# A change to a kernel

A Trainium2 kernel in raw Bass. Each change is traced through the code before it is run; then its result is given, and at the end why.

## The inputs

From the reference program:

~~~python
D_MODEL = 1024
BATCH = 1
SEQ = 1024
DEPTH = 2
DEC_BATCH = 1
DEC_SEQ = 1024
PAST_LEN = 128
N_GROUPS = 4
GROUP_W = D_MODEL // N_GROUPS
HEAD_DIM = 64
CONV_A_W = 3
MLA_HEADS = GROUP_W // HEAD_DIM
MLA_NOPE = 64
MLA_ROPE = 32
MLA_V = GROUP_W // MLA_HEADS
MLA_Q_RANK = 3 * D_MODEL // 16
MLA_KV_RANK = D_MODEL // 8
ROPE_THETA = 10000.0
CONV_C_W = 31
SWA_HEADS = GROUP_W // HEAD_DIM
SWA_KV_HEADS = 2
SWA_G = SWA_HEADS // SWA_KV_HEADS
WINDOW = 128
BLOCK = 128
N_BUCKETS = 32
MAX_DIST = 128
EPS = 1e-6
NEG = -1e30
IN_SIZES = (
    GROUP_W, GROUP_W, GROUP_W, GROUP_W,
    MLA_Q_RANK, MLA_KV_RANK, MLA_ROPE, GROUP_W,
    GROUP_W, GROUP_W, GROUP_W,
    SWA_HEADS * HEAD_DIM, SWA_KV_HEADS * HEAD_DIM,
    SWA_KV_HEADS * HEAD_DIM, GROUP_W,
)
IN_WIDTH = sum(IN_SIZES)
kernel_name = "hybrid_parallel_group_encoder"
_drawn_inputs = setup_inputs
def setup_inputs(seed: int = 0) -> dict:
    key = jax.random.key(seed)
    ks = jax.random.split(key, 20)
    f = jnp.float32
    nrm = lambda k, shape, sc: jax.random.normal(k, shape, f) * sc
    return {
        "x_prompt": jax.random.normal(ks[0], (BATCH, SEQ, D_MODEL), f),
        "x_sample": jax.random.normal(ks[1], (DEC_BATCH, DEC_SEQ, D_MODEL), f),
        "g_pre": 1.0 + nrm(ks[2], (DEPTH, D_MODEL), 0.01),
        "g_post": 1.0 + nrm(ks[3], (DEPTH, D_MODEL), 0.01),
        "w_in": nrm(ks[4], (DEPTH, D_MODEL, IN_WIDTH), D_MODEL ** -0.5),
        "w_out": nrm(ks[5], (DEPTH, N_GROUPS * GROUP_W, D_MODEL), (N_GROUPS * GROUP_W) ** -0.5),
        "conv_a_w": nrm(ks[6], (DEPTH, CONV_A_W, GROUP_W), CONV_A_W ** -0.5),
        "conv_a_b": nrm(ks[7], (DEPTH, GROUP_W), 0.01),
        "mla_g_q": 1.0 + nrm(ks[8], (DEPTH, MLA_Q_RANK), 0.01),
        "mla_w_q_up": nrm(ks[9], (DEPTH, MLA_Q_RANK, MLA_HEADS * (MLA_NOPE + MLA_ROPE)), MLA_Q_RANK ** -0.5),
        "mla_g_kv": 1.0 + nrm(ks[10], (DEPTH, MLA_KV_RANK), 0.01),
        "mla_w_kv_up": nrm(ks[11], (DEPTH, MLA_KV_RANK, MLA_HEADS * (MLA_NOPE + MLA_V)), MLA_KV_RANK ** -0.5),
        "conf_w_dw": nrm(ks[12], (DEPTH, CONV_C_W, GROUP_W), CONV_C_W ** -0.5),
        "conf_b_dw": nrm(ks[13], (DEPTH, GROUP_W), 0.01),
        "conf_ln_g": 1.0 + nrm(ks[14], (DEPTH, GROUP_W), 0.01),
        "conf_ln_b": nrm(ks[15], (DEPTH, GROUP_W), 0.01),
        "conf_w_pw": nrm(ks[16], (DEPTH, GROUP_W, GROUP_W), GROUP_W ** -0.5),
        "swa_sink": nrm(ks[17], (DEPTH, SWA_HEADS), 0.5),
        "rel_bias": nrm(ks[18], (N_BUCKETS, SWA_HEADS), 0.5),
    }
def setup_inputs(seed=0):
    import zlib
    import numpy as np
    out = dict(_drawn_inputs(seed))
    spreads = {}
    factors = {'g_post': 5.161,
     'conv_a_b': 5.527,
     'mla_g_q': 8.0,
     'mla_g_kv': 8.0,
     'conf_b_dw': 4.748,
     'conf_ln_g': 7.963,
     'conf_ln_b': 8.0,
     'swa_sink': 64.0}
    for name, (base, spread) in spreads.items():
        noise = np.random.default_rng([zlib.crc32(name.encode()), seed]).standard_normal(out[name].shape)
        drawn = base * np.exp(spread * noise) if base else spread * noise
        out[name] = __import__('jax').numpy.asarray(drawn.astype(out[name].dtype))
    for name, factor in factors.items():
        out[name] = (out[name] * factor).astype(out[name].dtype)
    return out
~~~

## The kernel

This version passes the check below. Parts that the changes do not touch are left out, as marked.

~~~python
import math
from contextlib import ExitStack
import numpy as np
import concourse.bass as bass
from concourse import mybir
F32 = mybir.dt.float32
F32R = mybir.dt.float32r
ACT = mybir.ActivationFunctionType
ALU = mybir.AluOpType
AX = mybir.AxisListType
P = 128
D = 1024
T = 1024
L = 2
S = 2
KD = D // P
NT = T // P
HALF = 512
GW = D // 4
HD = 64
HEADS = GW // HD
NOPE, ROPE = 64, 32
QR, KVR = 3 * D // 16, D // 8
# ... lines 24 to 29 left out
B_SCALE = (NOPE + ROPE) ** -0.5
D_SCALE = HD ** -0.5
CHUNKS = ["dq0", "dq1", "dk", "dv", "dg0", "dg1",
          "cvb0", "cva0", "cvb1", "cva1", "cg0", "cg1",
          "ac0", "ah0", "ab0", "ag0", "ac1", "ah1", "ab1", "ag1",
# ... lines 35 to 41 stand in the diff
RAW = CHUNKS[:16] + ["w_pw"] + CHUNKS[16:] + ["w_q", "w_kv"] + [f"w_out{k}" for k in range(KD)]
POS = {name: n for n, name in enumerate(RAW)}
RAWS = 3
STATS = 3
XS = 4
XP = 2
TH = ["dg0", "dg1", "cvb0", "cvb1", "cg0", "cg1", "ag0", "ag1", "bg0", "cz0", "cz1", "bg1"]
TH = {name: n + 1 for n, name in enumerate(TH)}
# ... lines 50 to 52 left out
P_CB = P_CW + 2 * TAPS_C
P_LG, P_LB = P_CB + 2, P_CB + 4
P_GQ, P_GKV = P_CB + 6, P_CB + 8
P_SINK = P_GKV + 1
# ... lines 57 to 62 stand in the diff
        self.eng, self.sem, self.n = eng, sem, 0
    def add(self, ins):
        self.n += 1
        ins.then_inc(self.sem, 1)
        return self.n
    def wait(self, n=None):
        n = self.n if n is None else n
        if n > 0:
            self.eng.wait_ge(self.sem, n)
def build(nc, x, w_in, w_out, w_q, w_kv, w_pw, par, g_pre, g_post, rel_bias, onehot, band, rope, y):
    with ExitStack() as ctx:
# ... lines 74 to 80 left out
        def at(name, shape, dt, addr):
            return nc.alloc_sbuf_tensor_at(name, shape, dt, offset=addr)
        def sem(name):
            return ctx.enter_context(nc.semaphore(name))
        r_big = region(64)
# ... lines 86 to 94 left out
        r_g = region(4)
        r_pw = region(4)
        r_small = region(3)
        r_xp = region(4 * XP)
        r_gpre = region(4)
        K = 1024
        hT = at("hT", [P, 2, KD, T], F32R, r_big)
# ... lines 102 to 108 stand in the diff
        Vb = at("Vb", [P, NT, HEADS, 2, HD], F32R, r_big)
        PTb = at("PTb", [P, 2, 2, NT, 256], F32R, r_big + 16 * K)
        Pb = at("Pb", [P, 2, T], F32, r_big + 48 * K)
        qrF = at("qrF", [P, 2, T], F32, r_big + 48 * K)
        qrR = at("qrR", [P, 2, T], F32R, r_big + 56 * K)
        cat = at("cat", [P, KD, T], F32, r_cat)
        stat = at("stat", [P, STATS, 2, KD, P], F32R, r_stat)
        catR = at("catR", [P, 2, 2, KD, P], F32R, r_stat)
        qlR = at("qlR", [P, 2, 2, T], F32R, r_stat)
        kvR = at("kvR", [P, 2, T], F32R, r_stat + 16 * K)
# ... lines 119 to 126 left out
        Qo = at("Qo", [P, 2, T], F32R, r_x)
        Ko = at("Ko", [P, 2, T], F32R, r_x + 8 * K)
# ... lines 129 to 131 left out
        rbc = at("rbc", [P, T], F32, r_u)
        krt = at("krt", [P, T], F32, r_u + 4 * K)
        kF2 = at("kF2", [P, T], F32, r_stat + 16 * K)
        qF2 = at("qF2", [P, T], F32, r_stat)
        rawD = at("rawD", [P, 4, T], F32, r_d)
        Qe = at("Qe", [P, 2, T], F32R, r_d)
        Ke = at("Ke", [P, 2, T], F32R, r_d + 8 * K)
        rawB = at("rawB", [P, 3, T], F32, r_b)
# ... lines 140 to 142 left out
        ropeT = at("ropeT", [P, 2, T], F32, r_rope)
# ... lines 144 to 151 left out
        ident = sm("ident", P)
        ones = sm("ones", 2)
        expo = sm("expo", NT)
        parT = sm("parT", P_N)
# ... lines 156 to 183 left out
        ps = ctx.enter_context(nc.psum_tensor("ps", [P, 8, 512], F32))
        vec_dram = nc.dram_tensor("bias_by_distance", (HEADS, P, 512), F32, kind="Internal")
        p_ld, p_st, p_rd, p_id, p_mm, p_bv = (sem(n) for n in ("p_ld", "p_st", "p_rd", "p_id", "p_mm", "p_bv"))
        with nc.Block() as block:
# ... lines 188 to 196 left out
            def _(sp):
# ... lines 198 to 206 left out
                for n in range(XP):
                    sp.dma_start(xp[:, n, :], x[0, n * P:(n + 1) * P, :]).then_inc(p_rd, 16)
                sp.dma_start(gpre[:, :], g_pre[0:1].broadcast_to([P, D])).then_inc(p_rd, 16)
                for i in range(RAWS):
                    sp.dma_start(raw[:, i, :], w_in[0, i]).then_inc(p_rd, 16)
                sp.dma_start(parT[:, :], par[0]).then_inc(p_rd, 16)
                sp.wait_ge(p_rd, 16 * (2 + XP + 1 + RAWS + 1))
            @block.tensor
            def _(pe):
                pe.wait_ge(p_ld, 48)
                pe.matmul(ps[0:HEADS, 0, :], rb[:, :], oh[:, :], start=True, stop=True).then_inc(p_mm, 1)
            @block.vector
            def _(dve):
                dve.wait_ge(p_mm, 1)
# ... lines 221 to 227 stand in the diff
                 "chi2 clo2 o_mm osq_ok ovar_ok ors_ok o1_ok o2_ok "
                 "free0 free1").split()
# ... lines 230 to 233 left out
        per_pass = list(q.values()) + x_ld + y_st + w_ld
        read_by = {"dv_t": ("vd_lo", 1), "bv0": ("vb_lo", NT // 2), "bv1": ("vb_lo", NT)}
# ... lines 236 to 252 left out
        def free_at(name):
            s_, value = read_by[name]
            return q[s_], value
        def pair(c):
            return ps[:, 2 * (c % 2):2 * (c % 2) + 2, :].rearrange("p b n -> p (b n)")
        def chunk_ps(name):
            return pair(C[name])
# ... lines 260 to 262 left out
        DU = [(n, kv) for n in range(NT) for kv in range(2)]
        CONV_STEPS = {C["cg0"] + i: t for i, t in enumerate(
            np.array_split(np.arange(TAPS_C), C["bq0"] - C["cg0"]))}
        with nc.Fori(0, L) as layer:
          with nc.Fori(0, S) as seq:
            with nc.Block() as block:
                @block.sync
                def _(sp):
# ... lines 271 to 291 left out
                    def load_raw(name):
# ... lines 293 to 295 left out
                        dst = raw[:, i % RAWS, :]
                        if name in CHUNKS:
                            src = w_in[lay, C[name]].rearrange("o p n -> (o p) n")
                        elif name == "w_pw":
                            dst, src = dst[:, 0:2 * GW], w_pw[lay].rearrange("o p n -> (o p) n")
                        elif name == "w_q":
                            src = w_q[lay].rearrange("o p n -> (o p) n")
                        elif name == "w_kv":
                            dst, src = dst[:, 0:512], w_kv[lay].rearrange("o p n -> (o p) n")
# ... lines 305 to 307 left out
                        sp.dma_start(dst, src).then_inc(w_ld[i % RAWS], 16)
                    with sp.If(layer < 1):
                        load_norm(x)
                    with sp.Else():
# ... lines 312 to 317 stand in the diff
                            if n < XS:
                                sp.wait_ge(q["bs_mm"], NB)
                            else:
                                sp.wait_ge(y_st[n % XS], 16)
# ... lines 322 to 324 left out
                    def store(n):
                        sp.wait_ge(q["o2_ok"], n + 1)
                        sp.dma_start(y[sq_, n * P:(n + 1) * P, :].rearrange("o p d -> (o p) d"),
                                     xs[:, n % XS, :]).then_inc(y_st[n % XS], 16)
                    sp.wait_ge(q["wlo"], len(RAW))
# ... lines 330 to 345 left out
                def _(pe):
# ... lines 347 to 357 left out
                    def wait_pair(c):
                        if c >= 2:
                            pe.wait_ge(*free_at(by_number[c - 2]))
# ... lines 361 to 394 left out
                    for name in CHUNKS:
# ... lines 396 to 399 left out
                        if name == "bq1":
                            pe.wait_ge(q["mcol_ok"], 1)
                            spread(bank45, mcol).then_inc(q["st_cp"], 1)
                            pe.wait_ge(q["bsq_ok"], 1)
                            column_sums(7, 0, [aC]).then_inc(q["st_b"], 1)
                        if name == "bkv":
                            pe.wait_ge(q["xsq_ok"], 2)
                            column_sums(6, 16, [uC[:, 0, 0:T], uC[:, 1, 0:T]]).then_inc(q["st_cp"], 1)
                            pe.wait_ge(q["bsq_ok"], 2)
                            pe.wait_ge(q["bstat_ok"], 1)
                            column_sums(7, NT, [aC[0:QR - P]]).then_inc(q["st_b"], 1)
                        if name == "bg0":
                            pe.wait_ge(q["crs_ok"], 1)
                            spread(bank45, crs).then_inc(q["st_cp"], 1)
# ... lines 414 to 419 stand in the diff
                        wait_pair(c)
                        for j in range(2):
                            for a, b in three:
                                z = (cHi, cLo)[b]
                                for h in range(2):
                                    last = mm(ps[:, 2 * (c % 2) + h, :], wpR[:, a, j, m * P:(m + 1) * P],
                                              z[:, j, h * HALF:(h + 1) * HALF],
                                              start=(j == 0 and (a, b) == (0, 0)),
                                              stop=(j == 1 and (a, b) == (1, 0)))
                        last.then_inc(q["ch_done"], 1)
# ... lines 430 to 452 stand in the diff
                        n, kv = DU[u]
                        _, nk, _ = keys(n)
# ... lines 455 to 459 left out
                        for b in range(nk):
                            for g in range(2):
                                last = tr(bank45[:, (2 * b + g) * P:(2 * b + g + 1) * P],
                                          Pd[:, u % 2, g, b * P:(b + 1) * P], ident[:, :])
                        last.then_inc(q["dt_mm"], 1)
                    def d_out(n):
# ... lines 466 to 471 stand in the diff
                            for g in range(2):
                                tr(ps[:, 6 + kv, (2 + g) * P:(3 + g) * P],
                                   drc[:, 2 * u + g:2 * u + g + 1].broadcast_to([P, P]), ident[:, :])
                        for kv in range(2):
                            pe.wait_ge(q["dpt_lo"], 2 * n + kv + 1)
                            for b in range(nk):
                                for part in range(2):
                                    last = mm(ps[:, 6 + kv, 0:2 * P], Vd[:, k0 + b, kv, :, :],
# ... lines 480 to 488 stand in the diff
                            d_scores(i)
                        if 1 <= i <= NU:
# ... lines 491 to 493 left out
                    pe.wait_ge(q["wlo"], POS["w_kv"] + 1)
                    for c, t0 in (("bv0", 0), ("bv1", NT // 2)):
                        pe.wait_ge(q["ds_ok"], NU)
                        wait_pair(C[c])
                        for i in range(NT // 2):
                            for a, b in three:
                                last = mm(chunk_ps(c)[:, i * GW:(i + 1) * GW],
# ... lines 501 to 503 left out
                    def q_up(banks, col):
                        for kt, rows in ((0, P), (1, QR - P)):
                            for a, b in three:
                                for h in range(2):
                                    last = mm(banks[:, h * HALF:(h + 1) * HALF], wup[0:rows, a, kt, col:col + P],
# ... lines 509 to 521 left out
                        q_up(chunk_ps(name), col).then_inc(q["ch_done"], 1)
# ... lines 523 to 587 left out
                    for n in range(NT):
# ... lines 589 to 591 left out
                        for k in range(KD):
                            if n == 0:
                                pe.wait_ge(q["wlo"], POS[f"w_out{k}"] + 1)
                            for a, b in three:
                                for h in range(2):
                                    last = mm(ps[:, 2 * (n % 2) + h, :], catR[:, n % 2, a, k, :],
# ... lines 598 to 602 left out
                def _(pool):
                    own = Chain(pool, q["own_pool"])
                    def rsqrt(dst, src, signal):
                        pool.tensor_tensor(dst, src, expo[:, 0:src.shape[1]], ALU.pow).then_inc(signal, 1)
                    for n in range(NT):
                        pool.wait_ge(q["sq_ok"], n + 1)
                        own.add(pool.tensor_scalar(ss[:, n:n + 1], ss[:, n:n + 1], 1.0 / D, EPS, ALU.mult, ALU.add))
                        own.wait()
                        rsqrt(rs[:, n:n + 1], ss[:, n:n + 1], q["rs_ok"])
                    pool.wait_ge(q["cvar_ok"], 1)
                    rsqrt(crs[:, :], cvar[:, :], q["crs_ok"])
                    pool.wait_ge(q["bstat_ok"], 3)
                    own.add(pool.tensor_tensor(brs[:, 0:NT], bvar[:, 0:NT], expo[:, :], ALU.pow))
# ... lines 616 to 621 stand in the diff
                @block.scalar
                def _(act):
                    bank45 = ps[:, 4:6, :].rearrange("p b n -> p (b n)")
# ... lines 625 to 638 left out
                    def split_hi(name):
                        i = POS[name]
                        if i >= RAWS:
                            act.wait_ge(w_ld[i % RAWS], 16 * (i // RAWS))
                        src = raw[:, i % RAWS, :]
                        if name in CHUNKS:
                            c = C[name]
                            if c >= STATS:
                                act.wait_ge(q["ch_done"], c - STATS + 1)
                            dst, src = stat[:, c % STATS, 0, :, :], src.rearrange("p (k m) -> p k m", m=P)
                        elif name == "w_pw":
                            dst, src = wpR[:, 0, :, :], src[:, 0:2 * GW].rearrange("p (k m) -> p k m", m=GW)
                        elif name == "w_q":
                            dst, src = wup[:, 0, 0:2, :], src.rearrange("p (k m) -> p k m", m=512)
                        elif name == "w_kv":
                            dst, src = wup[:, 0, 2, :], src[:, 0:512]
                        else:
                            if name == "w_out0":
                                act.wait_ge(q["k_lo"], HEADS)
                                act.wait_ge(q["qrope_ok"], HEADS)
                            dst = woR[int(name[5:])][:, 0, :]
                        act.activation(dst, src, ACT.Copy).then_inc(q["whi"], 1)
# ... lines 661 to 665 left out
                    def evacuate(name):
# ... lines 667 to 676 left out
                        elif kind == "ac":
# ... lines 678 to 680 left out
                            dst = aC[:, :]
                        else:
                            if name == "bq0":
                                act.wait_ge(*free_at("ag1"))
                            dst = rawB[:, C[name] - C["bq0"], :]
                        act.activation(dst, chunk_ps(name), ACT.Copy).then_inc(free_at(name)[0], 1)
                    def b_square(j):
                        rows = (P, QR - P, P)[j]
# ... lines 689 to 692 left out
                    for n in range(NT + 1):
                        if n < NT:
                            square_x(n)
                        if n == 2:
                            split_hi(CHUNKS[0])
                            split_hi(CHUNKS[1])
                        if n >= 1:
                            h_hi(n - 1)
                    ahead = [n for n in RAW if n in CHUNKS or n == "w_pw"][2:]
                    for c, name in enumerate(CHUNKS):
                        if ahead:
                            split_hi(ahead.pop(0))
                            if ahead and ahead[0] == "w_pw":
                                split_hi(ahead.pop(0))
# ... lines 707 to 714 stand in the diff
                                act.activation(uC[:, j, 0:T], accC[:, j, :], ACT.Square).then_inc(q["xsq_ok"], 1)
                        if name == "bg0":
# ... lines 717 to 719 left out
                            for j in range(2):
                                act.wait_ge(q["th_used"], TH[f"cz{j}"])
                                if j == 0:
# ... lines 723 to 751 stand in the diff
                        act.wait_ge(q["dm_ok"], u + 1)
                        for g in range(2):
                            c, m = 2 * u + g, dnm[:, 2 * (u % 2) + g:2 * (u % 2) + g + 1]
                            act.activation(dex[:, c:c + 1], parT[:, P_SINK + 2 * kv + g:P_SINK + 2 * kv + g + 1],
                                           ACT.Exp, bias=m)
                            last = act.activation(Pd[:, u % 2, g, 0:nk * P], Pd[:, u % 2, g, 0:nk * P], ACT.Exp,
                                                  bias=m, accum_out=dsm[:, c:c + 1])
                        last.then_inc(q["de_ok"], 1)
                    def d_hi(u):
                        n, kv = DU[u]
                        _, nk, _ = keys(n)
# ... lines 763 to 765 left out
                        act.activation(PTd[:, u % 3, 0, 0:nk * 2 * P], bank45[:, 0:nk * 2 * P], ACT.Copy).then_inc(q["dpt_hi"], 1)
                    def d_half(n):
                        act.wait_ge(q["do_mm"], n + 1)
                        if n == 0:
                            act.wait_ge(q["ch_done"], C["pw1"] + 1)
                        else:
                            act.wait_ge(q["do_ok"], n)
                        act.activation(tmpD[0:HD, :, :], ps[HD:P, 6:8, 0:P], ACT.Copy)
                        act.activation(tmpD[HD:P, :, :], ps[0:HD, 6:8, P:2 * P], ACT.Copy).then_inc(q["do_tmp"], 1)
                    NU = len(DU)
                    for i in range(NU + 3):
                        if 1 <= i <= NU:
                            d_hi(i - 1)
                        if i < NU:
# ... lines 780 to 785 stand in the diff
                        i = n % (NT // 2)
                        if i == 0:
                            act.wait_ge(q["ch_done"], C[name] + 1)
                        act.activation(Vb[:, n, :, 0, :], chunk_ps(name)[:, i * GW:(i + 1) * GW]
                                       .rearrange("p (h d) -> p h d", d=HD), ACT.Copy,
                                       scale=brs[:, NT + n:NT + n + 1]).then_inc(q["vb_hi"], 1)
                    act.wait_ge(q["qr_ok"], 1)
                    act.activation(qrR[:, 0, :], qrF[:, 0, :], ACT.Copy).then_inc(q["qr_hi"], 1)
                    def k_hi(h):
                        if h >= 2:
                            act.wait_ge(q["bs_mm"], (h - 1) * NT)
                        Kk, rows = ((Ke, slice(0, HD)), (Ko, slice(HD, P)))[h % 2]
                        act.wait_ge(*((q["kt_ok"], 1) if h < 2 else (q["kf2_ok"], 1)))
                        act.activation(Kk[rows, 0, :], (krt, kF2)[h // 2][rows, :], ACT.Copy).then_inc(q["k_hi"], 1)
                    def q_hi(h):
                        Q, rows = ((Qe, slice(0, HD)), (Qo, slice(HD, P)))[h % 2]
                        act.wait_ge(*((q["ch_done"], C["bqn0"] + 1) if h < 2 else (q["qf2_ok"], 1)))
                        act.activation(Q[rows, 0, :], (chunk_ps("bqn0"), qF2)[h // 2][rows, :], ACT.Copy).then_inc(q["q_hi"], 1)
                    def b_exp(u):
# ... lines 805 to 809 left out
                        act.activation(Pb[:, u % 2, :], pair(u), ACT.Exp, bias=bnb[:, u:u + 1],
                                       scale=rsq[:, u % NT:u % NT + 1], accum_out=bsm[:, u:u + 1]).then_inc(q["be_ok"], 1)
# ... lines 812 to 867 left out
                def _(dve):
# ... lines 869 to 872 left out
                    def minus(dst, a, hi):
                        return tt(dst, a, hi.bitcast(F32), ALU.subtract)
# ... lines 875 to 884 left out
                    def split_lo(name):
                        i = POS[name]
                        dve.wait_ge(q["whi"], i + 1)
                        src = raw[:, i % RAWS, :]
                        if name in CHUNKS:
                            s_ = stat[:, C[name] % STATS]
                            minus(s_[:, 1, :, :], src.rearrange("p (k m) -> p k m", m=P), s_[:, 0, :, :]).then_inc(q["wlo"], 1)
                        elif name == "w_pw":
                            minus(wpR[:, 1, :, :], src[:, 0:2 * GW].rearrange("p (k m) -> p k m", m=GW), wpR[:, 0, :, :]).then_inc(q["wlo"], 1)
                        elif name == "w_q":
                            minus(wup[:, 1, 0:2, :], src.rearrange("p (k m) -> p k m", m=512), wup[:, 0, 0:2, :]).then_inc(q["wlo"], 1)
                        elif name == "w_kv":
                            minus(wup[:, 1, 2, :], src[:, 0:512], wup[:, 0, 2, :]).then_inc(q["wlo"], 1)
                        else:
                            k = int(name[5:])
                            minus(woR[k][:, 1, :], src, woR[k][:, 0, :]).then_inc(q["wlo"], 1)
# ... lines 901 to 904 left out
                    def evacuate(name):
# ... lines 906 to 926 left out
                        elif kind == "ag":
                            dve.wait_ge(q["th_ok"], TH[name])
                            own.add(stt(cat[:, CAT[name], :], th[:, :], 1.0, chunk_ps(name), ALU.add, ALU.mult))
                            own.wait()
                            dve.wait_ge(*free_at(f"ab{j}"))
                            stt(cat[:, CAT[name], :], cat[:, CAT[name], :], 0.5, aC[:, :], ALU.mult, ALU.mult
                                ).then_inc(q["th_used"], 1)
                        elif kind[1:] == "g":
                            gate(name)
                    def conv_taps(taps):
                        for t in taps:
                            for j in range(2):
                                w = parT[:, P_CW + TAPS_C * j + int(t):P_CW + TAPS_C * j + int(t) + 1]
                                if t == 0:
                                    conv.add(ts(accC[:, j, :], uC[:, j, 0:T], w, None, ALU.mult))
                                else:
# ... lines 943 to 948 stand in the diff
                        if n == 2:
                            split_lo(CHUNKS[0])
                            split_lo(CHUNKS[1])
# ... lines 952 to 959 left out
                    for c, name in enumerate(CHUNKS):
                        if ahead:
                            split_lo(ahead.pop(0))
                            if ahead and ahead[0] == "w_pw":
                                split_lo(ahead.pop(0))
                        evacuate(name)
                        if c in CONV_STEPS:
                            if c == C["cg0"]:
                                dve.wait_ge(*free_at("cva0"))
# ... lines 969 to 974 stand in the diff
                                ts(accC[:, j, :], accC[:, j, :], 0.5, parT[:, P_CB + j:P_CB + j + 1],
                                   ALU.mult, ALU.add).then_inc(q["conv_ok"], 1)
# ... lines 977 to 979 left out
                        if name == "bq1":
                            dve.wait_ge(q["st_cp"], 2)
                            for j in range(2):
                                tt(accC[:, j, :], accC[:, j, :], bank45, ALU.subtract).then_inc(q["xc_ok"], 1)
                            dve.wait_ge(q["st_b"], 1)
                            ts(bvar[:, 0:NT], ps[:, 7, 0:NT], 1.0 / QR, EPS, ALU.mult, ALU.add).then_inc(q["bstat_ok"], 1)
                        if name == "bkv":
                            dve.wait_ge(q["st_cp"], 3)
                            ts(cvar[:, :], ps[:, 6, 16:16 + NT], 1.0 / GW, EPS, ALU.mult, ALU.add).then_inc(q["cvar_ok"], 1)
                            dve.wait_ge(q["st_b"], 2)
# ... lines 990 to 995 stand in the diff
                            for j in range(2):
                                own.add(tt(accC[:, j, :], accC[:, j, :], bank45, ALU.mult))
                            for j in range(2):
                                own.wait(own.n - 1 + j)
                                ts(accC[:, j, :], accC[:, j, :], parT[:, P_LG + j:P_LG + j + 1],
                                   parT[:, P_LB + j:P_LB + j + 1], ALU.mult, ALU.add).then_inc(q["y_ok"], 1)
                            dve.wait_ge(q["st_b"], 3)
                            ts(bvar[:, 2 * NT:3 * NT], ps[:, 7, 2 * NT:3 * NT], 1.0 / KVR, EPS, ALU.mult, ALU.add
                               ).then_inc(q["bstat_ok"], 1)
                            for j in range(2):
                                dve.wait_ge(q["th_ok"], TH[f"cz{j}"])
                                stt(accC[:, j, :], th[:, :], 1.0, accC[:, j, :], ALU.add, ALU.mult
                                    ).then_inc(q["th_used"], 1)
# ... lines 1009 to 1047 stand in the diff
                        s2 = 2 * (u % 2)
                        dve.wait_ge(q["ds_mm"], u + 1)
                        if u >= 2:
                            dve.wait_ge(q["dt_mm"], u - 1)
                        stt(Pd[:, u % 2, :, 0:nk * P], ps[:, s2:s2 + 2, 0:nk * P], D_SCALE,
                            bias[:, 2 * kv:2 * kv + 2, b0:b0 + nk * P], ALU.mult, ALU.add).then_inc(q["ds_ok"], 1)
                        dve.wait_ge(q["ds_ok"], u + 1)
                        own.add(dve.tensor_reduce(dmx[:, s2:s2 + 2], Pd[:, u % 2, :, 0:nk * P], AX.X, ALU.max))
                        own.wait()
# ... lines 1057 to 1064 left out
                    def d_lo(u):
                        n, kv = DU[u]
                        _, nk, _ = keys(n)
# ... lines 1068 to 1070 left out
                    def d_combine(n):
# ... lines 1072 to 1074 left out
                        own.wait()
                        own.add(tt(tmpD[0:HD, :, :], ps[0:HD, 6:8, 2 * P:3 * P], tmpD[0:HD, :, :], ALU.mult))
                        own.add(tt(tmpD[HD:P, :, :], ps[HD:P, 6:8, 3 * P:4 * P], tmpD[HD:P, :, :], ALU.mult))
                        own.wait()
                        y_ = cat[:, 6:8, n * P:(n + 1) * P]
                        stt(y_, tmpD[:, :, :], 0.5, y_, ALU.mult, ALU.mult).then_inc(q["do_ok"], 1)
                    NU = len(DU)
                    for i in range(NU + 3):
                        if i < NU:
                            d_max(i)
                        if i >= 2 and i % 2 == 0 and i <= NU:
                            d_recip((i - 2) // 2)
                        if 1 <= i <= NU:
# ... lines 1088 to 1093 stand in the diff
                        i = n % (NT // 2)
                        dve.wait_ge(q["vb_hi"], (n | 1) + 1)
                        stt(Vb[:, n, :, 1, :], chunk_ps(name)[:, i * GW:(i + 1) * GW].rearrange("p (h d) -> p h d", d=HD),
                                brs[:, NT + n:NT + n + 1], Vb[:, n, :, 0, :].bitcast(F32), ALU.mult, ALU.subtract
                                ).then_inc(q["vb_lo"], 1)
                    dve.wait_ge(q["ch_done"], C["rope"] + 1)
                    tt(qrF[:, 0, :], chunk_ps("rope"), ropeT[:, 0, :], ALU.mult).then_inc(free_at("rope")[0], 1)
                    dve.wait_ge(q["ch_done"], C["rope_sw"] + 1)
                    tt(qrF[:, 1, :], chunk_ps("rope_sw"), ropeT[:, 1, :], ALU.mult).then_inc(free_at("rope_sw")[0], 1)
                    dve.wait_ge(*free_at("rope"))
                    dve.wait_ge(*free_at("rope_sw"))
                    tt(qrF[:, 0, :], qrF[:, 0, :], qrF[:, 1, :], ALU.add).then_inc(q["qr_ok"], 1)
# ... lines 1106 to 1108 left out
                    def k_lo(h):
                        Kk, rows = ((Ke, slice(0, HD)), (Ko, slice(HD, P)))[h % 2]
                        dve.wait_ge(q["k_hi"], h + 1)
                        minus(Kk[rows, 1, :], (krt, kF2)[h // 2][rows, :], Kk[rows, 0, :]).then_inc(q["k_lo"], 1)
                    def q_lo(h):
                        Q, rows = ((Qe, slice(0, HD)), (Qo, slice(HD, P)))[h % 2]
# ... lines 1115 to 1218 left out
    rope = np.stack([np.tile(np.concatenate([cos, cos]), (4, 1)), np.tile(np.concatenate([-sin, sin]), (4, 1))])
# ... lines 1220 to 1258 left out
    onehot, band, rope = _constants()
# ... lines 1260 to 1277 left out
~~~

## The check

Each version is built for the chip and then run in the instruction-level simulator with its race detector on. The run must end, and the outputs must be finite and agree with the reference within bounds. A version can fail by a data race, a semaphore race, a deadlock, NaN or inf, wrong values, a read of memory that it has not written, or a refusal by the build. The simulator fills memory that was never written with NaN and refuses most reads of bytes that still belong to an earlier tile.

## Change 1, to the kernel above

~~~diff
--- before.py
+++ after.py
@@ -35,7 +35,7 @@
           "bq0", "bq1", "bkv", "bg0", "bg1"]
 C = {name: n for n, name in enumerate(CHUNKS)}
 NC = len(CHUNKS)
-LATER = ["pw0", "pw1", "bcast_kv", "dv_t", "bv0", "bv1", "rope", "rope_sw",
+LATER = ["dv_t", "pw0", "pw1", "bcast_kv", "bv0", "bv1", "rope", "rope_sw",
          "bk0", "bqn0"]
 for _n, _name in enumerate(LATER):
     C[_name] = NC + _n
@@ -57,6 +57,10 @@
 P_N = P_SINK + HEADS
 NB = HEADS * NT
 HEAD_AT = {NT + 2: 2, NT + 3: 2, 2 * NT + 2: 3, 2 * NT + 3: 3}
+K_AT = {name: (kv, r) for name, (kv, r) in zip(CHUNKS[3:], [(0, 0), (0, HD), (1, 0), (1, HD)])}
+LAT_AT = {3: 0, 4: 1, 5: 2}
+KE_AT = 6
+UP_AT = {10: "w_q", 11: "w_kv"}
 W_OUT_AT = {NB * 5 // 8 + 2 * k: k for k in range(EARLY)}
 class Chain:
     def __init__(self, eng, sem):
@@ -102,7 +106,8 @@
         woR = [at(f"woR{k}", [P, 2, D], F32R, a) for k, a in enumerate(
             [r_b, r_u, r_big + 56 * K, r_stat + 16 * K] + [r_big + 8 * K * k for k in range(KD - EARLY)])]
         Qst = at("Qst", [P, HEADS, T], F32R, r_big)
-        Kst = at("Kst", [P, 2, 2, T], F32R, r_big + 16 * K)
+        Kst = [[at(f"Kst{kv}{part}", [P, T], F32R, a) for part, a in enumerate(places)]
+               for kv, places in enumerate(((r_xp, r_xp + 4 * K), (r_g, r_gpre)))]
         Vd = at("Vd", [P, NT, 2, 2, HD], F32R, r_big + 32 * K)
         Pd = at("Pd", [P, 2, 2, 384], F32, r_big + 40 * K)
         PTd = at("PTd", [P, 3, 2, 768], F32R, r_big + 46 * K)
@@ -221,7 +226,7 @@
                 dve.tensor_tensor(bvec[:, :], ps[0:HEADS, 0, :], bandT[:, :], ALU.add).then_inc(p_bv, 1)
         names = ("next_ld gpost_ld sq_ok rs_ok xn_ok xt_ok hhi hlo whi wlo ch_done th_ok th_used "
                  "pads_ok own_dve own_pool conv_own conv_ok st_cp mcol_ok xc_ok xsq_ok cvar_ok crs_ok y_ok "
-                 "chi_ok clo_ok st_b bsq_ok bstat_ok brs_ok dst_hi dst_lo vd_hi vd_lo lat_hi lat_lo kr_ok "
+                 "chi_ok clo_ok st_b bsq_ok bstat_ok brs_ok dst_hi dst_lo kd_hi kd_lo vd_hi vd_lo lat_hi lat_lo kr_ok "
                  "ke_hi ke_lo ko_ok zero_ok ds_mm ds_ok dm_ok de_ok dr_ok dt_mm dpt_hi dpt_lo do_mm do_tmp do_ok "
                  "rbc_ok vb_hi vb_lo qr_ok qr_hi qr_lo kt_ok k_hi k_lo q_hi q_lo qrope_ok up2 kf2_ok qf2_ok "
                  "bs_mm bm_ok be_ok br_ok bt_mm bpt_hi bpt_lo bo_mm bo_tmp bo_ok "
@@ -312,6 +317,7 @@
                         load_norm(y)
                     for name in RAW[RAWS:]:
                         load_raw(name)
+                    sp.wait_ge(q["ds_mm"], 2 * NT)
                     load_g(g_post, q["gpost_ld"])
                     def residual(src):
                         for n in range(NT):
@@ -414,6 +420,11 @@
                             pe.wait_ge(q["bsq_ok"], 3)
                             pe.wait_ge(q["bstat_ok"], 2)
                             column_sums(7, 2 * NT, [aC]).then_inc(q["st_b"], 1)
+                    wait_pair(C["dv_t"])
+                    for n in range(NT):
+                        last = tr(chunk_ps("dv_t")[:, n * P:(n + 1) * P], rawD[:, 3, n * P:(n + 1) * P],
+                                  ident[:, :])
+                    last.then_inc(q["ch_done"], 1)
                     pe.wait_ge(q["clo_ok"], 2)
                     for m in range(2):
                         c = C[f"pw{m}"]
@@ -430,23 +441,19 @@
                     pe.wait_ge(q["brs_ok"], 1)
                     wait_pair(C["bcast_kv"])
                     spread(chunk_ps("bcast_kv"), brs[:, NT:2 * NT]).then_inc(q["ch_done"], 1)
-                    wait_pair(C["dv_t"])
-                    for n in range(NT):
-                        last = tr(chunk_ps("dv_t")[:, n * P:(n + 1) * P], rawD[:, 3, n * P:(n + 1) * P],
-                                  ident[:, :])
-                    last.then_inc(q["ch_done"], 1)
                     def d_scores(u):
                         n, kv = DU[u]
                         k0, nk, _ = keys(n)
                         if u >= 2:
                             pe.wait_ge(q["ds_ok"], u - 1)
                         else:
-                            pe.wait_ge(*free_at(("dv_t", "bcast_kv")[u]))
+                            pe.wait_ge(*free_at(("bcast_kv", "pw1")[u]))
+                            pe.wait_ge(q["dst_lo"], 2 * kv + 2)
                         for g in range(2):
                             for part in range(2):
                                 last = mm(ps[:, 2 * (u % 2) + g, 0:nk * P],
                                           Qst[:, 2 * kv + g, n * P:(n + 1) * P],
-                                          Kst[:, kv, part, k0 * P:(k0 + nk) * P],
+                                          Kst[kv][part][:, k0 * P:(k0 + nk) * P],
                                           start=(part == 0), stop=(part == 1))
                         last.then_inc(q["ds_mm"], 1)
                     def d_transpose(u):
@@ -466,6 +473,9 @@
                         k0, nk, _ = keys(n)
                         if n >= 1:
                             pe.wait_ge(q["do_ok"], n)
+                        else:
+                            pe.wait_ge(q["bstat_ok"], 3)
+                            pe.wait_ge(q["vd_lo"], 1)
                         pe.wait_ge(q["dr_ok"], n + 1)
                         for kv in range(2):
                             u = 2 * n + kv
@@ -480,9 +490,7 @@
                                               PTd[:, (2 * n + kv) % 3, part, b * 2 * P:(b + 1) * 2 * P],
                                               start=(b == 0 and part == 0), stop=(b == nk - 1 and part == 1))
                         last.then_inc(q["do_mm"], 1)
-                    pe.wait_ge(q["dst_lo"], 8)
-                    pe.wait_ge(q["vd_lo"], 1)
-                    pe.wait_ge(q["bstat_ok"], 3)
+                    pe.wait_ge(q["kd_lo"], 4)
                     NU = len(DU)
                     for i in range(NU + 2):
                         if i < NU:
@@ -616,6 +624,10 @@
                     rsqrt(brs[:, NT:2 * NT], bvar[:, 2 * NT:3 * NT], q["brs_ok"])
                     own.wait()
                     pool.tensor_scalar(rsq[:, :], brs[:, 0:NT], B_SCALE, None, ALU.mult).then_inc(q["brs_ok"], 1)
+                    pool.wait_ge(q["ch_done"], C["pw1"] + 1)
+                    pool.wait_ge(q["th_used"], len(TH))
+                    pool.memset(Ko[0:ROPE, :, :].bitcast(F32), 0.0).then_inc(q["zero_ok"], 1)
+                    pool.memset(Qo[0:ROPE, :, :].bitcast(F32), 0.0).then_inc(q["zero_ok"], 1)
                     for n in range(NT):
                         pool.wait_ge(q["ovar_ok"], n + 1)
                         rsqrt(ors[:, n:n + 1], oss[:, n:n + 1], q["ors_ok"])
@@ -707,8 +719,11 @@
                         evacuate(name)
                         if name in ("bq0", "bq1", "bkv"):
                             b_square(("bq0", "bq1", "bkv").index(name))
-                        if name == "bkv":
-                            pass
+                        if name in K_AT:
+                            kv, r2 = K_AT[name]
+                            r = HD * kv
+                            act.wait_ge(*free_at("dk"))
+                            act.activation(Kst[kv][0][r2:r2 + HD, :], rawD[r:r + HD, 2, :], ACT.Copy).then_inc(q["kd_hi"], 1)
                         if name == "bq1":
                             for j in range(2):
                                 act.wait_ge(q["xc_ok"], j + 1)
@@ -723,29 +738,37 @@
                                     act.wait_ge(q["st_cp"], 3)
                                 act.activation(cHi[:, j, :], accC[:, j, :], ACT.Copy).then_inc(q["chi_ok"], 1)
                     act.wait_ge(q["ch_done"], NC)
-                    for j, rows, dst in ((0, P, qlR[:, 0, 0, :]), (1, QR - P, qlR[0:QR - P, 1, 0, :]), (2, P, kvR[:, 0, :])):
-                        act.activation(dst, rawB[0:rows, j, :], ACT.Copy,
-                                       scale=parT[0:rows, P_GQ + j:P_GQ + j + 1]).then_inc(q["lat_hi"], 1)
-                    for h in range(HEADS):
+                    def qd_hi(h):
                         r = HD * (h % 2)
                         act.activation(Qst[r:r + HD, h, :], rawD[r:r + HD, h // 2, :], ACT.Copy).then_inc(q["dst_hi"], 1)
-                    for kv in range(2):
-                        r = HD * kv
-                        for r2 in range(0, P, HD):
-                            act.activation(Kst[r2:r2 + HD, kv, 0, :], rawD[r:r + HD, 2, :], ACT.Copy).then_inc(q["dst_hi"], 1)
-                    act.wait_ge(q["ch_done"], C["bcast_kv"] + 1)
-                    act.activation(rbc[:, :], chunk_ps("bcast_kv"), ACT.Copy).then_inc(free_at("bcast_kv")[0], 1)
+                    qd_hi(0)
                     act.wait_ge(q["ch_done"], C["dv_t"] + 1)
                     act.activation(Vd[:, :, :, 0, :], chunk_ps("dv_t").rearrange("p (t v d) -> p t v d", t=NT, v=2),
                                    ACT.Copy).then_inc(q["vd_hi"], 1)
-                    act.wait_ge(q["kr_ok"], 1)
-                    act.wait_ge(q["dst_lo"], 8)
-                    act.activation(Ke[HD:HD + ROPE, 0, :], rawB[HD:HD + ROPE, 1, :], ACT.Copy).then_inc(q["ke_hi"], 1)
-                    act.wait_ge(q["ke_lo"], 1)
-                    act.activation(Ko[ROPE:2 * ROPE, :, :], Ke[HD:HD + ROPE, :, :].bitcast(F32), ACT.Copy).then_inc(q["ko_ok"], 1)
-                    act.wait_ge(q["lat_lo"], 3)
-                    split_hi("w_q")
-                    split_hi("w_kv")
+                    for h in range(1, HEADS):
+                        qd_hi(h)
+                    act.wait_ge(q["ch_done"], C["bcast_kv"] + 1)
+                    act.activation(rbc[:, :], chunk_ps("bcast_kv"), ACT.Copy).then_inc(free_at("bcast_kv")[0], 1)
+                    def between(i):
+                        if i in LAT_AT:
+                            j = LAT_AT[i]
+                            rows, dst = ((P, qlR[:, 0, 0, :]), (QR - P, qlR[0:QR - P, 1, 0, :]), (P, kvR[:, 0, :]))[j]
+                            act.activation(dst, rawB[0:rows, j, :], ACT.Copy,
+                                           scale=parT[0:rows, P_GQ + j:P_GQ + j + 1]).then_inc(q["lat_hi"], 1)
+                        if i == KE_AT:
+                            act.wait_ge(q["kr_ok"], 1)
+                            act.wait_ge(q["dst_lo"], HEADS)
+                            act.wait_ge(q["kd_lo"], 4)
+                            act.activation(Ke[HD:HD + ROPE, 0, :], rawB[HD:HD + ROPE, 1, :], ACT.Copy).then_inc(q["ke_hi"], 1)
+                        if i == KE_AT + 2:
+                            act.wait_ge(q["ke_lo"], 1)
+                            act.wait_ge(q["th_used"], len(TH))
+                            act.wait_ge(q["bstat_ok"], 3)
+                            act.activation(Ko[ROPE:2 * ROPE, :, :], Ke[HD:HD + ROPE, :, :].bitcast(F32), ACT.Copy).then_inc(q["ko_ok"], 1)
+                        if i in UP_AT:
+                            act.wait_ge(q["lat_lo"], 3)
+                            act.wait_ge(q["ke_lo"], 1)
+                            split_hi(UP_AT[i])
                     def d_exp(u):
                         n, kv = DU[u]
                         _, nk, _ = keys(n)
@@ -780,6 +803,7 @@
                             d_exp(i)
                         if i >= 3 and i % 2:
                             d_half((i - 3) // 2)
+                        between(i)
                     act.wait_ge(q["brs_ok"], 2)
                     for n in range(NT):
                         name = ("bv0", "bv1")[2 * n // NT]
@@ -943,6 +967,7 @@
                                     conv.wait(conv.n - 1)
                                     conv.add(stt(accC[:, j, :], uC[:, j, int(t):int(t) + T], w, accC[:, j, :],
                                                  ALU.mult, ALU.add))
+                    k_r, k_s = slice(HD, HD + ROPE), slice(HD + ROPE, P)
                     for n in range(NT + 1):
                         if n < NT:
                             norm_x(n)
@@ -969,6 +994,11 @@
                                 dve.wait_ge(*free_at("cva1"))
                                 own.wait()
                             conv_taps(CONV_STEPS[c])
+                        if name in K_AT:
+                            kv, r2 = K_AT[name]
+                            r = HD * kv
+                            dve.wait_ge(q["kd_hi"], list(K_AT).index(name) + 1)
+                            minus(Kst[kv][1][r2:r2 + HD, :], rawD[r:r + HD, 2, :], Kst[kv][0][r:r + HD, :]).then_inc(q["kd_lo"], 1)
                         if name == "ag1":
                             conv.wait()
                             for j in range(2):
@@ -990,6 +1020,12 @@
                             dve.wait_ge(q["bstat_ok"], 1)
                             stt(bvar[:, 0:NT], ps[:, 7, NT:2 * NT], 1.0 / QR, bvar[:, 0:NT], ALU.mult, ALU.add
                                 ).then_inc(q["bstat_ok"], 1)
+                            dve.wait_ge(*free_at("bq1"))
+                            own.add(tt(cat[k_r, 3, :], rawB[k_s, 1, :], ropeT[k_s, 1, :], ALU.mult))
+                            own.add(tt(rawB[k_r, 1, :], rawB[k_r, 1, :], ropeT[k_r, 0, :], ALU.mult))
+                            own.wait()
+                            tt(rawB[k_r, 1, :], rawB[k_r, 1, :], cat[k_r, 3, :], ALU.add).then_inc(q["kr_ok"], 1)
+                            dve.wait_ge(q["kr_ok"], 1)
                         if name == "bg0":
                             dve.wait_ge(q["st_cp"], 4)
                             dve.wait_ge(q["xsq_ok"], 2)
@@ -1009,39 +1045,33 @@
                             for j in range(2):
                                 dve.wait_ge(q["chi_ok"], j + 1)
                                 minus(cLo[:, j, :], accC[:, j, :], cHi[:, j, :]).then_inc(q["clo_ok"], 1)
-                    dve.wait_ge(*free_at("bq1"))
-                    k_r, k_s = slice(HD, HD + ROPE), slice(HD + ROPE, P)
-                    dve.wait_ge(q["lat_hi"], 3)
-                    for j, rows, dst in ((0, P, qlR[:, 0, :, :]), (1, QR - P, qlR[0:QR - P, 1, :, :]), (2, P, kvR[:, :, :])):
-                        stt(dst[:, 1, :], rawB[0:rows, j, :], parT[0:rows, P_GQ + j:P_GQ + j + 1],
-                            dst[:, 0, :].bitcast(F32), ALU.mult, ALU.subtract).then_inc(q["lat_lo"], 1)
+                    def qd_lo(h):
+                        r = HD * (h % 2)
+                        dve.wait_ge(q["dst_hi"], h + 1)
+                        minus(Qst[HD - r:P - r, h, :], rawD[r:r + HD, h // 2, :], Qst[r:r + HD, h, :]).then_inc(q["dst_lo"], 1)
+                    qd_lo(0)
+                    dve.wait_ge(q["vd_hi"], 1)
+                    minus(Vd[:, :, :, 1, :], chunk_ps("dv_t").rearrange("p (t v d) -> p t v d", t=NT, v=2),
+                          Vd[:, :, :, 0, :]).then_inc(q["vd_lo"], 1)
+                    qd_lo(1)
                     for m in range(2):
                         dve.wait_ge(q["ch_done"], C[f"pw{m}"] + 1)
                         dve.wait_ge(*free_at(f"cg{m}"))
                         stt(cat[:, 4 + m, :], chunk_ps(f"pw{m}"), 0.25, cat[:, 4 + m, :], ALU.mult, ALU.mult
                             ).then_inc(free_at(f"pw{m}")[0], 1)
-                    own.add(tt(krt[k_r, :], rawB[k_s, 1, :], ropeT[k_s, 1, :], ALU.mult))
-                    own.add(tt(rawB[k_r, 1, :], rawB[k_r, 1, :], ropeT[k_r, 0, :], ALU.mult))
-                    own.wait()
-                    tt(rawB[k_r, 1, :], rawB[k_r, 1, :], krt[k_r, :], ALU.add).then_inc(q["kr_ok"], 1)
-                    for h in range(HEADS):
-                        r = HD * (h % 2)
-                        dve.wait_ge(q["dst_hi"], h + 1)
-                        minus(Qst[HD - r:P - r, h, :], rawD[r:r + HD, h // 2, :], Qst[r:r + HD, h, :]).then_inc(q["dst_lo"], 1)
-                    dve.wait_ge(q["dst_hi"], 8)
-                    for kv in range(2):
-                        r = HD * kv
-                        for r2 in range(0, P, HD):
-                            minus(Kst[r2:r2 + HD, kv, 1, :], rawD[r:r + HD, 2, :], Kst[r:r + HD, kv, 0, :]).then_inc(q["dst_lo"], 1)
-                    dve.wait_ge(q["vd_hi"], 1)
-                    minus(Vd[:, :, :, 1, :], chunk_ps("dv_t").rearrange("p (t v d) -> p t v d", t=NT, v=2),
-                          Vd[:, :, :, 0, :]).then_inc(q["vd_lo"], 1)
-                    dve.wait_ge(q["ke_hi"], 1)
-                    minus(Ke[k_r, 1, :], rawB[k_r, 1, :], Ke[k_r, 0, :]).then_inc(q["ke_lo"], 1)
-                    dve.memset(Ko[0:ROPE, :, :].bitcast(F32), 0.0).then_inc(q["zero_ok"], 1)
-                    dve.memset(Qo[0:ROPE, :, :].bitcast(F32), 0.0).then_inc(q["zero_ok"], 1)
-                    split_lo("w_q")
-                    split_lo("w_kv")
+                        qd_lo(2 + m)
+                    def between(i):
+                        if i in LAT_AT:
+                            j = LAT_AT[i]
+                            rows, dst = ((P, qlR[:, 0, :, :]), (QR - P, qlR[0:QR - P, 1, :, :]), (P, kvR[:, :, :]))[j]
+                            dve.wait_ge(q["lat_hi"], j + 1)
+                            stt(dst[:, 1, :], rawB[0:rows, j, :], parT[0:rows, P_GQ + j:P_GQ + j + 1],
+                                dst[:, 0, :].bitcast(F32), ALU.mult, ALU.subtract).then_inc(q["lat_lo"], 1)
+                        if i == KE_AT:
+                            dve.wait_ge(q["ke_hi"], 1)
+                            minus(Ke[k_r, 1, :], rawB[k_r, 1, :], Ke[k_r, 0, :]).then_inc(q["ke_lo"], 1)
+                        if i in UP_AT:
+                            split_lo(UP_AT[i])
                     def d_max(u):
                         n, kv = DU[u]
                         k0, nk, b0 = keys(n)
@@ -1088,6 +1118,7 @@
                             d_lo(i - 1)
                         if i >= 4 and i % 2 == 0:
                             d_combine((i - 4) // 2)
+                        between(i)
                     dve.wait_ge(q["brs_ok"], 2)
                     for n in range(NT):
                         name = ("bv0", "bv1")[2 * n // NT]
~~~

### Trace

1. Hunks in order.
 - `LATER`: `dv_t` moves ahead of `pw0`, which shifts the pair parities of `dv_t`, `pw0`, `pw1` and `bcast_kv`.
 - New tables `K_AT`, `LAT_AT`, `KE_AT`, `UP_AT`.
 - `Kst` becomes four [P, T] tiles: `r_xp`, `r_xp+4K` for kv 0, and `r_g`, `r_gpre` for kv 1.
 - Semaphores `kd_hi`, `kd_lo` are added.
 - SP: a `ds_mm` wait before the `g_post` load.
 - PE: `dv_t` transposes move earlier. First-score waits change, `d_out(0)` gains waits, and the pre-loop wait is `kd_lo` 4.
 - Pool: takes the two memsets of `Ko`, `Qo`.
 - ACT: K copies move into the chunk loop, and latents, `Ke`, `Ko` and up-weights move into `between`.
 - DVE: K low parts move into the chunk loop, the rotated key moves to `bkv` with scratch `cat[k_r, 3]`, and `between` mirrors ACT.

2. `LATER` and the pairs. There are 25 chunks (6+6+8+5), so NC = 25. Now `dv_t`=25, `pw0`=26, `pw1`=27, `bcast_kv`=28, `bv0`=29. PE issues `dv_t`, then pw0 and pw1, then bcast, which agrees with the numbering for `ch_done`. `d_scores(0)` uses banks 0-1, an even pair last held by 28 = bcast_kv; `d_scores(1)` uses the odd pair, last held by 27 = pw1. The code waits on `("bcast_kv", "pw1")[u]`, which matches.

3. Does the new place of `Kst` collide with the tenants of those regions? Each tile is 1024 × 4 = 4 KiB; `r_xp` has 4·XP = 8 KiB, and `r_g` and `r_gpre` have 4 each, so all fit. The first K write follows `act.wait_ge(*free_at("dk"))`. The `dk` matmuls need all of `hT`, hence every normalised tile, hence the reads of `xp` and `gpre` are behind it. The `g_post` load now waits `ds_mm` ≥ 16, and NU = 8 × 2 = 16, so the scores have read `Kst` by then. Any prefetch of the next pass placed after `sp.wait_ge(q["wlo"], len(RAW))` falls after the w_out splits, later than the D scores. No collision appears here.

4. Could that SP wait deadlock? It stands after all raw loads and before residual loads. Scores need no residual, and `w_q`, `w_kv` were loaded already by `load_raw`. The wait is met.

5. The K split, run by hand. `CHUNKS[3:]` zipped with four pairs gives dv→(0,0), dg0→(0,64), dg1→(1,0), cvb0→(1,64).
 ACT writes `Kst[kv][0][r2:r2 + HD, :]` from `rawD[r:r + HD, 2, :]` with r = 64·kv:
 - dv: Kst[0][0] rows 0-63, kd_hi 1.
 - dg0: Kst[0][0] rows 64-127, kd_hi 2.
 - dg1: Kst[1][0] rows 0-63, kd_hi 3.
 - cvb0: Kst[1][0] rows 64-127, kd_hi 4.
 DVE waits `kd_hi` ≥ index + 1 and then reads `Kst[kv][0][r:r + HD, :]`, whose start is r, not r2:
 - dv: rows 0-63 of Kst[0][0], written at kd_hi 1. Good.
 - dg0: rows 0-63 again. Good.
 - dg1: r = 64, so rows 64-127 of Kst[1][0], with the wait at only 3. Those rows are written by the increment to 4.
 - cvb0: rows 64-127, wait 4. Good.

6. Does something else order the dg1 read after ACT's fourth copy, or before it? The removed code had `dve.wait_ge(q["dst_hi"], 8)` before any K subtraction, covering all four copies; that wait went with the block. After `evacuate("dg1")`, DVE's only new wait is `kd_hi` 3. ACT's fourth copy comes after `evacuate("cvb0")`, whose inputs are `ch_done` 7 and at most the release of `th`. The latter is signalled within DVE's `evacuate("dg1")`, before the subtraction. `split_hi` at c = 6 handles chunk 8 and needs a raw slot freed by `wlo` 6, which DVE gave at c = 3. None of these comes after the subtraction, so the read and the write of rows 64-127 are ordered in neither direction. ACT and DVE are independent instruction streams synchronised only through semaphores, as the Trainium skill's page on the architecture states.

7. What does the read return? ACT still has a chunk's matmuls to wait for, so on the likely timing DVE reads first. In the first trip rows 64-127 at `r_g` have no writer under this name; the prologue's printed loads touch `xp`, `gpre`, `raw` and `parT`. In later trips the old `g_post` lies there. The result goes to Kst[1][1] rows 0-63, the low part of kv head 1. A NaN there would reach the scores. Some prologue lines that could alias `r_g` are left out.

8. The remaining places. `qd_lo(h)` waits `dst_hi` h+1 and reads the rows `qd_hi(h)` wrote, so it is in step. In `d_scores` for u < 2, `dst_lo` ≥ 2·kv + 2 covers Q heads 2·kv and 2·kv+1. Does the cross wait stall? `qd_lo(2)` and `qd_lo(3)` need pw0 and pw1, which PE issues beforehand. Good.

9. `between`: ACT at i = 3, 4, 5 raises `lat_hi` 1..3; DVE waits j+1 in the same trips. `Ke` at i = 6 waits `kr_ok`, raised at `bkv`, and `dst_lo` 4 plus `kd_lo` 4, all issued earlier on DVE. At i = 8 ACT waits `ke_lo` 1, from DVE's trip 6. At i = 10 and 11 `split_hi` waits `lat_lo` 3. No cycle shows.

10. Pool memsets write `Ko[0:32]`, `Qo[0:32]` after `pw1` is done and `th_used` = 12, the length of `TH`; ACT's `Ko[32:64]` touches other partitions. Both operands are SBUF, legal for Pool. The rotated key uses `cat[k_r, 3]` as scratch at `bkv`; b gates come later on the same DVE queue, after `kr_ok` is waited on. That closes.

11. Weighing: one fault, certain on every schedule as an unordered pair: DVE's dg1 read of Kst[1][0] rows 64-127 against ACT's cvb0 write. The same read may first be seen as a read of unwritten bytes or as NaN, since the read probably comes first in time in trip one. The missing ordering is the root, so the forecast is that the race detector reports a data race on that tile.

Verdict before the run: it fails with a data race (chance of passing: 4 in 100).

### Result

The version read memory that it had not written, or went out of bounds.

~~~text
RuntimeError: Attempt to read data for sbuf tensor Kst10_61 (id: 18) accessed memory that's uninitialized
~~~

## Trying a fix

Steps 5 to 7 found it: "Kst10" is kv 1, part 0, and the uninitialized bytes are rows 64-127, read for dg1 at kd_hi 3. The source half must be copied first; swapping K_AT's last two pairs supplies that without mixing start partitions.

~~~diff
--- before.py
+++ after.py
@@ -58,5 +58,5 @@
 NB = HEADS * NT
 HEAD_AT = {NT + 2: 2, NT + 3: 2, 2 * NT + 2: 3, 2 * NT + 3: 3}
-K_AT = {name: (kv, r) for name, (kv, r) in zip(CHUNKS[3:], [(0, 0), (0, HD), (1, 0), (1, HD)])}
+K_AT = {name: (kv, r) for name, (kv, r) in zip(CHUNKS[3:], [(0, 0), (0, HD), (1, HD), (1, 0)])}
 LAT_AT = {3: 0, 4: 1, 5: 2}
 KE_AT = 6
~~~

At dg1 ACT now writes rows 64-127 before kd_hi 3, and DVE reads exactly those rows. At cvb0 ACT writes the disjoint rows 0-63. All four copies and subtractions remain, so kd_lo still reaches 4 and every half is filled. No space or count changes. The remaining risk is a later fault hidden by this early stop, likely in the moved tiles, scratch or Pool memsets; a pass is more likely. Chance of passing: 82 in 100.

The patched version passed the check.

The pass confirms that the order of kv 1's two copies was the fault and that no other fault stops the check; the patched version was not run on a chip. The swap cures it and adds no wait, so the change gives up nothing. Moving kv 1's subtractions behind the `cvb0` copy would also mend it; no run tested that.

## Why change 1 failed

The deciding rule is the code's own count: a wait does not cover the rows that a copy after the counted ones writes. Before the change, `dve.wait_ge(q["dst_hi"], 8)` stood ahead of every K subtraction and covered all four copies. A chip would be harmed: engines synchronise only through semaphores, so DVE may subtract whatever `r_g` holds, and the wrong low part feeds the scores.

The trace in hindsight. Steps 5 and 6 found the pair, and step 7 predicted that DVE probably reads first, from rows with no writer under that name. Step 11 then set that aside: "The missing ordering is the root, so the forecast is that the race detector reports a data race". The check's own text says that never-written memory is caught, and in the first pass the early read meets such rows before ACT's later write exists. Ranking by what is met first pointed to a refused read of unwritten memory.

Steps 5, 6 and 7 hold as the deciding ones, and the run of the patched version bears out the pairing by hand.

To carry over. When one wait for a whole group of copies is split into a wait per piece, compare the partition rows each consumer reads with the rows that the awaited count has written; for rows outside them, look for another wait that orders the read after their write. If the unordered read comes first in time on never-written rows, expect an uninitialised read rather than a race report.
